# A change to a kernel

A Trainium2 kernel in raw Bass. Each change is traced through the code before it is run; then its result is given, and at the end why.

## The inputs

From the reference program:

~~~python
D_MODEL = 1024
BATCH = 1
SEQ = 256
DEPTH = 2
N_A = DEPTH // 2
N_B = DEPTH - N_A
N_DENSE = (DEPTH + 1) // 2
N_MOE = DEPTH // 2
HEAD_DIM = 128
N_HEADS_A = D_MODEL // HEAD_DIM
N_KV_HEADS_A = 2
GROUP_A = N_HEADS_A // N_KV_HEADS_A
N_IDX_HEADS = 8
IDX_DIM = 64
MAX_TOPK = 256
N_HEADS_B = D_MODEL // HEAD_DIM
ROPE_THETA = 500000.0
ROT_FRAC = 4
Q_BLOCK = 128
NORM_EPS = 1e-6
D_FF = 2816
N_EXPERTS = 8
TOP_K_EXPERTS = 2
A_Q = N_HEADS_A * HEAD_DIM
A_K = N_KV_HEADS_A * HEAD_DIM
A_V = N_KV_HEADS_A * HEAD_DIM
A_QI = N_IDX_HEADS * IDX_DIM
A_KI = IDX_DIM
A_WI = N_IDX_HEADS
A_IN = A_Q + A_K + A_V + A_QI + A_KI + A_WI
A_SPLITS = (A_Q, A_Q + A_K, A_Q + A_K + A_V, A_Q + A_K + A_V + A_QI, A_Q + A_K + A_V + A_QI + A_KI)
KV_B = 2 * N_HEADS_B * HEAD_DIM
kernel_name = "yoco_dsa_stickbreaking_moe_block"
_drawn_inputs = setup_inputs
def setup_inputs(seed: int = 0) -> dict:
    key = jax.random.key(seed)
    ks = iter(jax.random.split(key, 32))
    def w(shape, fan_in):
        return jax.random.normal(next(ks), shape, jnp.float32) * (fan_in ** -0.5)
    def gain(shape):
        return 1.0 + 0.02 * jax.random.normal(next(ks), shape, jnp.float32)
    return {
        "x": jax.random.normal(next(ks), (BATCH, SEQ, D_MODEL), jnp.float32),
        "a_norm_w": gain((N_A, D_MODEL)),
        "a_w_in": w((N_A, D_MODEL, A_IN), D_MODEL),
        "a_q_norm_w": gain((N_A, HEAD_DIM)),
        "a_k_norm_w": gain((N_A, HEAD_DIM)),
        "a_w_out": w((N_A, A_Q, D_MODEL), A_Q),
        "kv_norm_w": gain((D_MODEL,)),
        "kv_w": w((D_MODEL, KV_B), D_MODEL),
        "b_norm_w": gain((N_B, D_MODEL)),
        "b_w_q": w((N_B, D_MODEL, N_HEADS_B * HEAD_DIM), D_MODEL),
        "b_w_out": w((N_B, N_HEADS_B * HEAD_DIM, D_MODEL), N_HEADS_B * HEAD_DIM),
        "ffn_norm_w": gain((DEPTH, D_MODEL)),
        "dense_w_gate_up": w((N_DENSE, D_MODEL, 2 * D_FF), D_MODEL),
        "dense_w_down": w((N_DENSE, D_FF, D_MODEL), D_FF),
        "moe_router_w": w((N_MOE, D_MODEL, N_EXPERTS), D_MODEL),
        "moe_w_gate_up": w((N_MOE, N_EXPERTS, D_MODEL, 2 * D_FF), D_MODEL),
        "moe_w_down": w((N_MOE, N_EXPERTS, D_FF, D_MODEL), D_FF),
    }
def setup_inputs(seed=0):
    import zlib
    import numpy as np
    out = dict(_drawn_inputs(seed))
    spreads = {}
    factors = {'a_q_norm_w': 3.475, 'a_k_norm_w': 3.697, 'kv_norm_w': 2.736, 'b_norm_w': 3.362}
    for name, (base, spread) in spreads.items():
        noise = np.random.default_rng([zlib.crc32(name.encode()), seed]).standard_normal(out[name].shape)
        drawn = base * np.exp(spread * noise) if base else spread * noise
        out[name] = __import__('jax').numpy.asarray(drawn.astype(out[name].dtype))
    for name, factor in factors.items():
        out[name] = (out[name] * factor).astype(out[name].dtype)
    return out
~~~

## The kernel

This version passes the check below. Parts that the changes do not touch are left out, as marked.

~~~python
import concourse.bass as bass
from concourse import mybir
from concourse.alu_op_type import AluOpType as ALU
from contextlib import ExitStack
P = 128
TOK = 256
NT = TOK // P
DM = 1024
KD = DM // P
HD = 128
NH = 8
NKV = 2
GROUP = NH // NKV
IH, ID = 8, 64
# ... lines 15 to 18 left out
FSTEP = 256
STEPS = F // FSTEP
NEXP = 8
SLOTS = 96
CHUNKS = -(-TOK // SLOTS)
JOBS = NEXP * CHUNKS
RING = 4
EPS = 1e-6
SCALE = HD ** -0.5
NOT_CAUSAL = -1.0e38
TAKEN = -2.0e38
# ... lines 30 to 41 stand in the diff
            moe_w_gate_up, moe_w_down, consts, out):
    f32, f32r, i32 = mybir.dt.float32, mybir.dt.float32r, mybir.dt.int32
    ACT = mybir.ActivationFunctionType
    AX = mybir.AxisListType
    ctx = ExitStack()
    with ctx:
        def sb(name, shape, dt=f32):
            return ctx.enter_context(nc.sbuf_tensor(name, shape, dt))
        def sem(name):
            return ctx.enter_context(nc.semaphore(name))
        up_ring = sb("up_ring", [P, RING, 4096])
        dn_ring = sb("dn_ring", [P, RING, 2048])
        up_hi = sb("up_hi", [P, 2, 2048], f32r)
        up_lo = sb("up_lo", [P, 2, 2048], f32r)
        dn_hi = sb("dn_hi", [P, 2, DM], f32r)
        dn_lo = sb("dn_lo", [P, 2, DM], f32r)
        cst = sb("cst", [P, K_END])
# ... lines 59 to 63 left out
        hid_hi = sb("hid_hi", [P, 512], f32r)
        hid_lo = sb("hid_lo", [P, 512], f32r)
        router_hi = sb("router_hi", [P, KD * NEXP], f32r)
        router_lo = sb("router_lo", [P, KD * NEXP], f32r)
        work = sb("work", [P, 6 * 384])
# ... lines 69 to 76 left out
        qk_rs = sb("qk_rs", [P, 3, NT, GROUP])
        w_idx = sb("w_idx", [P, NT, IH])
        top8 = sb("top8", [P, NT, 8])
        soft = sb("soft", [P, 3, NT * NH])
        rt = sb("rt", [P, 10, NT, NEXP])
# ... lines 82 to 91 stand in the diff
        def proj(c, cols):
            return u[:, :, c:c + cols] if c < DM else pj_rest[:, :, c - DM:c - DM + cols]
        scratch = dn_ring[:, :, :].rearrange("p s c -> p (s c)")
# ... lines 95 to 119 left out
        absz = [two_heads(work[:, 768 * j:768 * j + 768]) for j in range(2)]
        neg = absz
        lb = [two_heads(u_flat[:, 768 * j:768 * j + 768]) for j in range(2)]
        lk = [two_heads(v) for v in (work[:, 1536:2304], take(768))]
        d_silu = work[:, 0:1024].rearrange("p (b f c) -> p b f c", b=2, f=2)
# ... lines 125 to 132 stand in the diff
        route_T = work[0:NEXP, 0:TOK]
        m_y = q_flat[0:SLOTS, 0:DM]
# ... lines 135 to 144 stand in the diff
        first_in = sem("first_in")
        up_in = [sem(f"up_in{s}") for s in range(RING)]
        dn_in = [sem(f"dn_in{s}") for s in range(RING)]
        up_h, up_l, up_used = sem("up_h"), sem("up_l"), sem("up_used")
        dn_h, dn_l, dn_used = sem("dn_h"), sem("dn_l"), sem("dn_used")
        router_h, router_l = sem("router_h"), sem("router_l")
        nw_ps, nw_done = sem("nw_ps"), sem("nw_done")
        h_done = sem("h_done")
        sumsq, ms_done, root_done, rs_done, u_done = (sem(n) for n in ("sumsq", "ms_done", "root_done", "rs_done", "u_done"))
        uT_ps, uT_h, uT_l = sem("uT_ps"), sem("uT_h"), sem("uT_l")
        proj_ps, proj_sb = sem("proj_ps"), sem("proj_sb")
        idx_roped, idx_T, idx_T_sb = sem("idx_roped"), sem("idx_T"), sem("idx_T_sb")
        idx_qk, rel_done = sem("idx_qk"), sem("rel_done")
        qk_ms, qk_root, qk_rstd, qk_scaled, qk_roped = (sem(n) for n in ("qk_ms", "qk_root", "qk_rstd", "qk_scaled", "qk_roped"))
        qk_T, qk_T_sb = sem("qk_T"), sem("qk_T_sb")
        logits_ps, rowmax_done, exp_done, prob_done = sem("logits_ps"), sem("rowmax_done"), sem("exp_done"), sem("prob_done")
        probT_ps, probT_sb = sem("probT_ps"), sem("probT_sb")
        o_ps, o_h, o_l = sem("o_ps"), sem("o_h"), sem("o_l")
        res_ps = sem("res_ps")
        dve_chain = sem("dve_chain")
        silu_done, hid_raw, hid_h, hid_l = sem("silu_done"), sem("hid_raw"), sem("hid_h"), sem("hid_l")
        bk_sb, bq_sb = sem("bk_sb"), sem("bq_sb")
        z_ps, z_log, keep_raw, keep_done = sem("z_ps"), sem("z_log"), sem("keep_raw"), sem("keep_done")
        after_ps, expo_done, stick_raw, stick_done = sem("after_ps"), sem("expo_done"), sem("stick_raw"), sem("stick_done")
        v_ps, v_sb = sem("v_ps"), sem("v_sb")
        routeT_ps, routeT_sb = sem("routeT_ps"), sem("routeT_sb")
        route_ps, route_top, route_exp, sel_done = sem("route_ps"), sem("route_top"), sem("route_exp"), sem("sel_done")
        rank_ps, jobs_known = sem("rank_ps"), sem("jobs_known")
        e_silu, e_raw, e_hT, e_hT_h, e_hT_l = sem("e_silu"), sem("e_raw"), sem("e_hT"), sem("e_hT_h"), sem("e_hT_l")
        e_y_act, e_y_dve = sem("e_y_act"), sem("e_y_dve")
# ... lines 175 to 180 stand in the diff
        def ffn_up(s):
            return up_ring[:, s, :].rearrange("p (k g c) -> p k g c", k=KD, g=2)
        def ffn_dn(s):
# ... lines 184 to 194 left out
        def job_dn_arrived(i, k):
            last = max(n for n in range(STEPS) if n % RING == (STEPS + i) % RING)
            return job_arrived(STEPS, i, k, dn_arrived(last), 1)
        def job_free(first, i, k):
            last_user = i - RING if i >= RING else max(range(i, STEPS, RING)) - STEPS
# ... lines 200 to 209 stand in the diff
            return ring[:, n % 2, 0:cols]
        def raw_piece(n, cols=512):
            return up_ring[:, (n // 2) % RING, 4 * cols * (n % 2):4 * cols * (n % 2 + 1)]
# ... lines 213 to 215 left out
        def _(sp):
            for t in range(NT):
                sp.dma_start(h[:, t, :], x[0, P * t:P * t + P, :]).then_inc(x_in, 16)
            sp.dma_start(cst[:, :], consts).then_inc(consts_in, 16)
            sp.dma_start(norm_rows[KD * NORM_B:KD * NORM_B + KD, :], b_norm_w[0].rearrange("(k c) -> k c", c=P))\
              .then_inc(rows_in, 16)
            def columns(n, w, c0, cols=512):
                if n >= RING:
                    sp.wait_ge(up_l, 2 * (n - RING + 1))
                src = w.rearrange("(k p) c -> p k c", p=P)[:, :, c0:c0 + cols]
# ... lines 226 to 236 left out
            for i in range(STEPS + DN_LATE):
                if i < STEPS:
                    n = T_DENSE + i
                    sp.wait_ge(up_l, 2 * (n - RING + 1))
                    for g in range(2):
                        sp.dma_start(ffn_up(n % RING)[:, :, g, :], dup[:, :, g, FSTEP * i:FSTEP * (i + 1)])\
                          .then_inc(up_in[n % RING], 16)
                m = i - DN_LATE
                if m == 0:
                    sp.wait_ge(o_ps, 2)
                if m >= RING:
                    sp.wait_ge(dn_l, 2 * (m - RING + 1))
                if m >= 0:
                    sp.dma_start(ffn_dn(m % RING), ddn[:, 2 * m:2 * m + 2, :]).then_inc(dn_in[m % RING], 16)
            for first, w, c0 in ((T_BQ, b_w_q[0], 0), (T_BK, kv_w, 0), (T_BV, kv_w, DM), (T_BO, b_w_out[0], 0)):
                for j in range(2):
                    columns(first + j, w, c0 + 512 * j)
            eup = moe_w_gate_up[0].rearrange("e (k p) (g c) -> e p k g c", p=P, g=2)
# ... lines 255 to 263 stand in the diff
                sp.dma_start(ffn_dn(s), src.rearrange("e p b n -> (e p) b n")).then_inc(dn_in[s], 16)
            for i in range(RING):
                sp.wait_ge(up_l, 2 * (T_MOE + i - RING + 1))
                expert_up(i, 0)
                m = i - DN_LATE
                if m == 0:
                    sp.wait_ge(o_ps, 4)
                if m >= 0:
                    sp.wait_ge(dn_l, 2 * (STEPS + m - RING + 1))
                    expert_dn(m, 0)
            def job(k, e, next_e, last=False):
                for i in range(RING, STEPS + RING):
# ... lines 276 to 279 left out
                    if m < STEPS or not last:
                        sp.wait_ge(dn_l, job_free(STEPS, m % STEPS, k + m // STEPS))
# ... lines 282 to 284 left out
            sp.wait_ge(jobs_known, 1)
            last_job = sp.value_load(n_last_job[0:1, 0:1], min_val=NEXP - 1, max_val=JOBS - 1)
            with sp.If(last_job > NEXP - 1):
                for c in range(1, CHUNKS):
                    job(c * NEXP - 1, NEXP - 1, 0)
                    with sp.Fori(0, NEXP - 1) as e:
# ... lines 291 to 299 stand in the diff
                src = h if n in (0, 3) else u
                for t in range(NT):
                    if n == 0:
                        pe.wait_ge(x_in, 16 * NT)
                    elif n == 3:
# ... lines 305 to 312 left out
            def product(ps, a_hi, a_lo, b_hi, b_lo, start, stop, shared=False):
                pe.matmul(ps, a_hi, b_hi, start=start, stop=False, skip_group_check=shared)
                pe.matmul(ps, a_hi, b_lo, start=False, stop=False, skip_group_check=shared)
                return pe.matmul(ps, a_lo, b_hi, start=False, stop=stop, skip_group_check=shared)
            def token_columns(n, t, ps, cols=512):
                hi, lo = (buffer(b, n, 4 * cols).rearrange("p (k c) -> p k c", k=4) for b in (up_hi, up_lo))
# ... lines 319 to 323 left out
            def residual_product(n0, first_bank):
                for n in range(2 * n0, 2 * n0 + 4):
                    half = n // 2 - n0
# ... lines 327 to 336 left out
            def project(j, halves=(0, 1)):
                cols = IN_COLS[j][1]
# ... lines 339 to 364 left out
            def index_scores(t, heads, first_bank):
                keys = P * (t + 1)
                for n, i in enumerate(heads):
                    part = slice(ID * (i % 2), ID * (i % 2) + ID)
# ... lines 369 to 473 left out
            def sticks_after(j):
# ... lines 475 to 477 left out
                for i in range(2):
                    ps, src = bank[4 + i], lk[j % 2][:, i, :]
# ... lines 480 to 524 left out
            routed = rt[:, 5]
            pe.matmul(bank[0][:, 0:8], before, routed[:, 0, :], start=True, stop=True)
            pe.matmul(bank[0][:, 8:16], ones, routed[:, 0, :], start=True, stop=False)
            pe.matmul(bank[0][:, 8:16], before, routed[:, 1, :], start=False, stop=True)
# ... lines 529 to 607 stand in the diff
                for i in range(FIRST, STEPS + FIRST):
                    iteration(k, i, last)
# ... lines 610 to 612 left out
            with pe.Fori(0, NEXP - 1) as k:
                job(k)
            pe.wait_ge(jobs_known, 1)
            last_job = pe.value_load(n_last_job[0:1, 0:1], min_val=NEXP - 1, max_val=JOBS - 1)
            with pe.If(last_job > NEXP - 1):
# ... lines 618 to 626 stand in the diff
                n = KD * w.shape[0]
                act.dma_start(norm_rows[KD * r:KD * r + n, :], w.rearrange("l (k c) -> (l k) c", c=P)).then_inc(rows_in, 16)
# ... lines 629 to 631 left out
            def copy(out_, in_, scale=1.0):
                return act.activation(out_, in_, ACT.Copy, scale=scale)
            def up_piece(n):
                if n == 0:
                    act.wait_ge(first_in, 16)
                elif n % 2 == 0 or n == 1:
                    act.wait_ge(up_in[(n // 2) % RING], up_arrived(n // 2))
                if n >= 2:
                    act.wait_ge(up_used, n - 1)
                cols = piece_cols(n)
# ... lines 642 to 682 left out
            def proj_copy(j):
                c, cols = IN_COLS[j]
# ... lines 685 to 709 left out
            def relu_scores(n):
                act.wait_ge(idx_qk, n + 1)
                for odd in range(2):
                    ps = bank[(4, 6, 0)[n] + odd]
                    if n == 0:
                        dst, src = rel0[:, odd:8:2, :], ps.rearrange("p (i s) -> p i s", i=4)
# ... lines 716 to 772 left out
            for i in range(STEPS):
# ... lines 774 to 779 left out
                gate = pair[i % 2][:, :].rearrange("p (f c) -> p f c", f=2)[:, :, 0:TOK]
# ... lines 781 to 858 left out
            def gathered(k):
                act.wait_ge(e_u, k + 1)
                act.wait_ge(up_used, job_piece(T_MOE, 0, 0, k))
                copy(m_u_hi, m_u).then_inc(e_u_h, 1)
            def dn_step(k, i):
                for p in range(2):
                    if p == 0:
# ... lines 866 to 885 stand in the diff
                    if i < STEPS or not last:
                        up_half(k, i, p)
                    if i == STEPS and p == 0 and not last:
# ... lines 889 to 903 stand in the diff
                    iteration(k, i, last)
            gathered(0)
            for i in range(1, FIRST):
                iteration(0, i)
            with act.Fori(0, NEXP - 1) as k:
                job(k)
            act.wait_ge(jobs_known, 1)
            last_job = act.value_load(n_last_job[0:1, 0:1], min_val=NEXP - 1, max_val=JOBS - 1)
# ... lines 912 to 916 left out
        def _(pool):
# ... lines 918 to 920 left out
            def mask_keep(j):
                pool.wait_ge(keep_raw, j + 1)
                pool.tensor_tensor(diagonal(lk[j % 2]), diagonal(lk[j % 2]), mask, ALU.mult).then_inc(keep_done, 1)
            def mask_stick(j):
                pool.wait_ge(stick_raw, j + 1)
                v = diagonal(att[:, 2 * j:2 * j + 2, :])
                pool.tensor_tensor(v, v, mask, ALU.mult).then_inc(stick_done, 1)
            pool.wait_ge(consts_in, 16)
            mask_keep(0)
            mask_keep(1)
            mask_stick(0)
            mask_keep(2)
            mask_stick(1)
# ... lines 934 to 939 stand in the diff
            def mark(ins):
                marks[0] += 1
                ins.then_inc(dve_chain, 1)
# ... lines 943 to 955 left out
            def up_piece(n):
                cols = piece_cols(n)
# ... lines 958 to 1081 left out
            for g in range(3):
# ... lines 1083 to 1085 left out
                for b in range(2):
                    part = prob[:, b * n // 2:(b + 1) * n // 2, :]
# ... lines 1088 to 1108 left out
            for i in range(STEPS):
# ... lines 1110 to 1115 left out
                up = pair[i % 2][:, :].rearrange("p (f c) -> p f c", f=2)[:, :, TOK:2 * TOK]
# ... lines 1117 to 1120 left out
                dve.tensor_tensor(d_lo, d_raw[:, i % 2], d_hi.bitcast(f32), ALU.subtract).then_inc(hid_l, 1)
                dn_piece(2 * i + 1)
            dve.wait_ge(dn_used, 2 * STEPS)
            for half in range(2):
                for t in range(NT):
                    c = slice(512 * half, 512 * half + 512)
                    dve.tensor_tensor(h[:, t, c], h[:, t, c], bank[4 + 2 * t + half], ALU.add).then_inc(h_done, 1)
# ... lines 1128 to 1130 left out
            up_piece(n)
            uT_part(2, NORM_B)
            for m in range(1, 5):
                up_piece(n + m)
            uT_part(3, NORM_KV)
            up_piece(n + 5)
            for j in range(2):
                dve.wait_ge(up_used, 2 * (T_BQ + j + 1))
                dve.tensor_copy(q_T[:, 4 * j:4 * j + 4, :], pair[j][:, :].rearrange("p (i t) -> p i t", i=4)).then_inc(bq_sb, 1)
            for m in range(6, 10):
                up_piece(n + m)
            def both_banks(ps):
# ... lines 1143 to 1172 left out
            def up_half(k, i, p):
                dve.wait_ge(up_h, job_piece(T_MOE, i, p + 1, k))
                dve.tensor_tensor(buffer(up_lo, p, 2048), raw_piece(2 * (T_MOE + i % STEPS) + p),
# ... lines 1176 to 1184 stand in the diff
            wide = [P, NT, NEXP]
            for t in range(NT):
                last = rstd(3, t)
# ... lines 1188 to 1197 left out
            first, second = top8[:, :, 0:1], top8[:, :, 1:2]
# ... lines 1199 to 1218 left out
            def pick(j):
                for t in range(NT):
                    last = dve.tensor_scalar(m_pick[:, t, :], slot_no, slot_of[:, t, bass.ds(j, 1)], None, ALU.is_equal)
                last.then_inc(e_pick, 1)
            slots = [dve.tensor_scalar(slot_of[:, :, NEXP * c:NEXP * (c + 1)], rank, NO_SLOT - SLOTS * c, None, ALU.add)
                     for c in range(CHUNKS)]
            reads(mark(slots[-1]))
            pick(0)
            for c in range(CHUNKS):
                dve.tensor_copy(gate_of[:, :, 1 + NEXP * c:1 + NEXP * (c + 1)], gate)
# ... lines 1229 to 1234 stand in the diff
                w = nw[:, KD * NORM_F1:KD * (NORM_F1 + 1)].rearrange("p (b j) -> p b j", b=2).unsqueeze(3)\
                    .to_broadcast([P, 2, 4, SLOTS])
                src = pair[2][:, :].rearrange("p (b c) -> p b c", b=2)[:, :, 0:4 * SLOTS].rearrange("p b (j c) -> p b j c", j=4)
                dve.tensor_tensor(m_u.rearrange("p (b j c) -> p b j c", b=2, j=4), src, w, ALU.mult).then_inc(e_u, 1)
            def gathered_lo(k):
# ... lines 1240 to 1293 stand in the diff
            dve.wait_ge(jobs_known, 1)
            up_half(0, 0, 0)
            up_half(0, 0, 1)
# ... lines 1297 to 1300 left out
            with dve.Fori(0, NEXP - 1) as k:
                job(k)
            last_job = dve.value_load(n_last_job[0:1, 0:1], min_val=NEXP - 1, max_val=JOBS - 1)
            with dve.If(last_job > NEXP - 1):
# ... lines 1305 to 1312 stand in the diff
    r = np.arange(P)
    c[:, K_ID:K_ID + P] = np.eye(P)
    c[:, K_BEFORE:K_BEFORE + P] = r[:, None] < r[None, :]
    c[:, K_AFTER:K_AFTER + P] = r[:, None] > r[None, :]
    c[:, K_ONES:K_ONES + P] = 1.0
# ... lines 1318 to 1323 stand in the diff
        c[:, k:k + 32] = fn(angle).reshape(NT, P, 16).transpose(1, 0, 2).reshape(P, 32)
    return c
# ... lines 1326 to 1340 left out
~~~

## The check

Each version is built for the chip and then run in the instruction-level simulator with its race detector on. The run must end, and the outputs must be finite and agree with the reference within bounds. A version can fail by a data race, a semaphore race, a deadlock, NaN or inf, wrong values, a read of memory that it has not written, or a refusal by the build. The simulator fills memory that was never written with NaN and refuses most reads of bytes that still belong to an earlier tile.

## Change 1, to the kernel above

~~~diff
--- before.py
+++ after.py
@@ -30,12 +30,13 @@
 MASKED = -1.0e30
 NO_SLOT = -1.0e4
 K_ID, K_BEFORE, K_AFTER, K_ONES, K_IMASK, K_SLOT, K_COS, K_SIN = 0, 128, 256, 384, 512, 768, 864, 896
-K_EPS = 928
-K_END = 929
+K_EPS, K_ROW = 928, 929
+K_END = 945
 NORM_A, NORM_F0, NORM_F1, NORM_KV, NORM_B = range(5)
 T_IN, T_OUT, T_DENSE = 0, 5, 7
 T_BQ, T_BK, T_BV, T_BO = T_DENSE + STEPS, T_DENSE + STEPS + 2, T_DENSE + STEPS + 4, T_DENSE + STEPS + 6
 T_MOE = T_BO + 2
+GROUPS = (STEPS + 1) // 2
 IN_COLS = [(C_QI, 512), (C_KI, 72), (C_K, 512), (0, 512), (512, 512)]
 def program(nc, x, a_norm_w, a_w_in, a_q_norm_w, a_k_norm_w, a_w_out, kv_norm_w, kv_w, b_norm_w,
             b_w_q, b_w_out, ffn_norm_w, dense_w_gate_up, dense_w_down, moe_router_w,
@@ -82,10 +83,15 @@
         slot_of = sb("slot_of", [P, NT, JOBS + 1])
         gate_of = sb("gate_of", [P, NT, JOBS + 1])
         n_last_job = sb("n_last_job", [P, 1], i32)
+        rows_f = sb("rows_f", [P, 8, NT, NEXP])
+        rows_i = sb("rows_i", [P, 2, NT], i32)
+        tick = sb("tick", [1, 1])[:, :]
+        y_rows = nc.dram_tensor("y_rows", (JOBS * SLOTS, DM), f32, kind="Internal").ap()
         ident, before, after = cst[:, K_ID:K_ID + P], cst[:, K_BEFORE:K_BEFORE + P], cst[:, K_AFTER:K_AFTER + P]
         ones, imask = cst[:, K_ONES:K_ONES + P], cst[:, K_IMASK:K_IMASK + 2 * P]
         eps = cst[:, K_EPS:K_EPS + 1]
         slot_no = cst[:, K_SLOT:K_SLOT + SLOTS]
+        expert_row = cst[:, K_ROW:K_ROW + NT * NEXP].rearrange("p (t e) -> p t e", t=NT)
         cos = cst[:, K_COS:K_COS + 32].rearrange("p (t f) -> p t f", t=NT)
         sin = cst[:, K_SIN:K_SIN + 32].rearrange("p (t f) -> p t f", t=NT)
         pj_rest = work[:, 0:NT * (A_IN - DM)].rearrange("p (t c) -> p t c", t=NT)
@@ -125,8 +131,7 @@
         d_raw = work[:, 1024:2048].rearrange("p (b f c) -> p b f c", b=2, f=2)
         d_hi = hid_hi[:, :].rearrange("p (f c) -> p f c", f=2)
         d_lo = hid_lo[:, :].rearrange("p (f c) -> p f c", f=2)
-        m_silu = work[0:SLOTS, 0:768].rearrange("p (b c) -> p b c", b=3)
-        m_raw = work[0:SLOTS, 768:1536].rearrange("p (b c) -> p b c", b=3)
+        m_hid = work[0:SLOTS, 0:1024].rearrange("p (b c) -> p b c", b=2)
         m_pick = work[:, 1536:1536 + NT * SLOTS].rearrange("p (t c) -> p t c", t=NT)
         m_pickT = work[0:SLOTS, 1792:1792 + TOK]
         q_flat = q_T[:, :, :].rearrange("p h t -> p (h t)")
@@ -135,10 +140,12 @@
         m_u = q_flat[:, DM:DM + KD * SLOTS]
         m_u_hi = uT_hi[:, :, :].rearrange("p k t -> p (k t)")[:, 0:KD * SLOTS]
         m_u_lo = uT_lo[:, :, :].rearrange("p k t -> p (k t)")[:, 0:KD * SLOTS]
-        m_hT_hi = hid_hi[:, 0:4 * SLOTS].rearrange("p (b f c) -> p b f c", b=2, f=2)
-        m_hT_lo = hid_lo[:, 0:4 * SLOTS].rearrange("p (b f c) -> p b f c", b=2, f=2)
+        m_hT_hi = hid_hi[:, 0:4 * SLOTS].rearrange("p (f c) -> p f c", f=4)
+        m_hT_lo = hid_lo[:, 0:4 * SLOTS].rearrange("p (f c) -> p f c", f=4)
+        y_first = u
+        y_second = up_ring[:, (T_MOE + 7) % RING, 0:NT * DM].rearrange("p (t c) -> p t c", t=NT)
         pair = [ctx.enter_context(nc.psum_tensor(f"pair{i}", [P, 1024], f32)) for i in range(4)]
-        step_bank = (0, 1, 7)
+        tile_bank = (0, 1, 7)
         bank = [pair[i // 2][:, 512 * (i % 2):512 * (i % 2) + 512] for i in range(8)]
         consts_in, x_in, rows_in, qkw_in, router_in = (sem(n) for n in
             ("consts_in", "x_in", "rows_in", "qkw_in", "router_in"))
@@ -175,6 +182,10 @@
         e_pick, e_pickT, e_pickT_sb = sem("e_pick"), sem("e_pickT"), sem("e_pickT_sb")
         e_gather, e_u, e_u_h, e_u_l = sem("e_gather"), sem("e_u"), sem("e_u_h"), sem("e_u_l")
         e_scatter, e_added, out_done = sem("e_scatter"), sem("e_added"), sem("out_done")
+        y_out, y_saved = sem("y_out"), sem("y_saved")
+        y_in_first = [sem(f"y_in_first{t}") for t in range(NT)]
+        y_in_second = [sem(f"y_in_second{t}") for t in range(NT)]
+        row_step = sem("row_step")
         block = ctx.enter_context(nc.Block())
         def up_tile(n, cols=512):
             return up_ring[:, n % RING, 0:KD * cols].rearrange("p (k c) -> p k c", k=KD)
@@ -200,10 +211,18 @@
             return k * (2 * STEPS) + 2 * (first + last_user + 1)
         FIRST = 3
         DN_LATE = 2
-        def step_buffer(i):
-            return 2 if i % STEPS == STEPS - 1 else i % STEPS % 2
-        def last_step_in_buffer(i):
-            return max(j for j in range(-STEPS, i) if step_buffer(j) == step_buffer(i))
+        def tile_cols(i):
+            return 512 if i % STEPS < STEPS - 1 else FSTEP
+        def hidden_blocks(g):
+            return 4 if g % GROUPS < GROUPS - 1 else 2
+        def silu_group(i):
+            if i == STEPS + 1:
+                return GROUPS
+            return i // 2 if i % 2 and i <= STEPS else None
+        def hidden_group(i):
+            if i == STEPS + 2:
+                return GROUPS
+            return i // 2 - 1 if i % 2 == 0 and 2 <= i <= STEPS + 1 else None
         def job_piece(first, i, p, k):
             return k * (2 * STEPS) + (2 * (first + i) + p)
         def buffer(ring, n, cols):
@@ -255,9 +274,16 @@
             edn = moe_w_down[0].rearrange("e (b p) n -> e p b n", p=P)
             def expert_up(i, e):
                 s = (T_MOE + i) % RING
-                for g in range(2):
-                    src = eup[bass.ds(e, 1), :, :, g, FSTEP * i:FSTEP * (i + 1)]
-                    sp.dma_start(ffn_up(s)[:, :, g, :], src.rearrange("e p k c -> (e p) k c")).then_inc(up_in[s], 16)
+                if i < STEPS - 1:
+                    c = 512 * (i // 2)
+                    for part in range(2):
+                        src = eup[bass.ds(e, 1), :, 4 * part:4 * part + 4, i % 2, c:c + 512]
+                        sp.dma_start(up_tile(T_MOE + i)[:, 4 * part:4 * part + 4, :], src.rearrange("e p k c -> (e p) k c"))\
+                          .then_inc(up_in[s], 16)
+                else:
+                    for g in range(2):
+                        src = eup[bass.ds(e, 1), :, :, g, FSTEP * i:FSTEP * (i + 1)]
+                        sp.dma_start(ffn_up(s)[:, :, g, :], src.rearrange("e p k c -> (e p) k c")).then_inc(up_in[s], 16)
             def expert_dn(i, e):
                 s = (STEPS + i) % RING
                 src = edn[bass.ds(e, 1), :, 2 * i:2 * i + 2, :]
@@ -291,9 +317,11 @@
                         job(e + c * NEXP, e, e + 1)
             job(last_job, NEXP - 1, None, last=True)
             for t in range(NT):
-                sp.wait_ge(e_added, last_job * NT + (NT + t + 2))
-                sp.dma_start(out[0, P * t:P * t + P, :], h[:, t, :]).then_inc(out_done, 16)
-            sp.wait_ge(out_done, 16 * NT)
+                for half in range(2):
+                    c = slice(512 * half, 512 * half + 512)
+                    sp.wait_ge(e_added, 2 * t + half + 1)
+                    sp.dma_start(out[0, P * t:P * t + P, c], h[:, t, c]).then_inc(out_done, 16)
+            sp.wait_ge(out_done, 16 * 2 * NT)
         @block.tensor
         def _(pe):
             def uT_blocks(n):
@@ -529,79 +557,76 @@
             pe.matmul(bank[0][:, 16:24], ones, routed[:, 0, :], start=True, stop=False)
             pe.matmul(bank[0][:, 16:24], ones, routed[:, 1, :], start=False, stop=True).then_inc(rank_ps, 1)
             def gather(j):
-                pe.wait_ge(e_pick, j * 2 + 1)
+                pe.wait_ge(e_pick, j + 1)
                 for b in range(KD):
                     for t in range(NT):
                         c = SLOTS * (b % 4)
                         mm = pe.matmul(bank[4 + b // 4][:, c:c + SLOTS], u[:, t, P * b:P * b + P], m_pick[:, t, :],
                                        start=(t == 0), stop=(t == NT - 1))
                 mm.then_inc(e_gather, 1)
-            def scatter(k, t):
-                if t == 0:
-                    pe.wait_ge(e_y_act, k + 1)
-                    pe.wait_ge(e_y_dve, k + 1)
-                    pe.wait_ge(e_pickT_sb, k + 1)
-                else:
-                    pe.wait_ge(e_added, k * NT + 2)
-                for half in range(2):
-                    c = slice(512 * half, 512 * half + 512)
-                    mm = pe.matmul(pair[2][:, c], m_pickT[:, P * t:P * t + P], m_y[:, c], start=True, stop=True)
-                mm.then_inc(e_scatter, 1)
-            def expert_up(k, i):
-                for p in range(2):
-                    pe.wait_ge(up_l, job_piece(T_MOE, i, p + 1, k))
-                    if i % STEPS == 0 and p == 0:
-                        pe.wait_ge(e_u_l, k + (i // STEPS + 1))
-                    if i >= 2 and p == 0:
-                        if i == STEPS - 1:
-                            pe.wait_ge(e_pickT_sb, k + 2)
-                        else:
-                            pe.wait_ge(e_raw, k * STEPS + (last_step_in_buffer(i) + 1))
-                    hi, lo = (buffer(b, p, 2048).rearrange("p (k c) -> p k c", k=4) for b in (up_hi, up_lo))
-                    for j in range(4):
-                        c = slice(SLOTS * (4 * p + j), SLOTS * (4 * p + j + 1))
-                        mm = product(bank[step_bank[step_buffer(i)]][0:SLOTS, :], m_u_hi[:, c], m_u_lo[:, c],
-                                     hi[:, j, :], lo[:, j, :], p == 0 and j == 0, p == 1 and j == 3)
-                    mm.then_inc(up_used, 1)
-            def hidden_T(k, i):
-                pe.wait_ge(e_raw, k * STEPS + (i + 1))
-                if i > 0:
-                    pe.wait_ge(e_hT_l, k * STEPS + i)
-                for f in range(2):
-                    mm = pe.transpose(bank[6][:, SLOTS * f:SLOTS * f + SLOTS], m_raw[:, step_buffer(i), P * f:P * f + P],
+            def tile_free(k, i):
+                tile = i % STEPS
+                seen = GROUPS * (i // STEPS)
+                if tile == 0:
+                    pe.wait_ge(e_raw, k * GROUPS + (seen - 1))
+                elif tile == 1:
+                    pe.wait_ge(e_raw, k * GROUPS + seen)
+                elif tile >= 3 and tile % 2 == 1:
+                    pe.wait_ge(e_silu, k * GROUPS + (seen + tile // 2))
+                elif tile >= 4:
+                    pe.wait_ge(e_raw, k * GROUPS + (seen + tile // 2 - 1))
+            def expert_up(k, i, p):
+                pe.wait_ge(up_l, job_piece(T_MOE, i, p + 1, k))
+                if i % STEPS == 0 and p == 0:
+                    pe.wait_ge(e_u_l, k + (i // STEPS + 1))
+                if i >= 3 and p == 0:
+                    tile_free(k, i)
+                hi, lo = (buffer(b, p, 2048).rearrange("p (k c) -> p k c", k=4) for b in (up_hi, up_lo))
+                for j in range(4):
+                    c = slice(SLOTS * (4 * p + j), SLOTS * (4 * p + j + 1))
+                    mm = product(bank[tile_bank[i % STEPS % 3]][0:SLOTS, :], m_u_hi[:, c], m_u_lo[:, c],
+                                 hi[:, j, :], lo[:, j, :], p == 0 and j == 0, p == 1 and j == 3)
+                mm.then_inc(up_used, 1)
+            def hidden_T(k, g):
+                pe.wait_ge(e_raw, k * GROUPS + (g + 1))
+                if g > 0:
+                    pe.wait_ge(e_hT_l, k * GROUPS + g)
+                for f in range(hidden_blocks(g)):
+                    mm = pe.transpose(bank[6][:, SLOTS * f:SLOTS * f + SLOTS], m_hid[:, g % GROUPS % 2, P * f:P * f + P],
                                       ident[0:SLOTS, 0:SLOTS])
                 mm.then_inc(e_hT, 1)
             def expert_dn(k, i):
                 for f in range(2):
                     pe.wait_ge(dn_l, job_piece(STEPS, i, f + 1, k))
                     if f == 0:
-                        pe.wait_ge(e_hT_l, k * STEPS + (i + 1))
+                        pe.wait_ge(e_hT_l, k * GROUPS + (GROUPS * (i // STEPS) + i % STEPS // 2 + 1))
                     if i % STEPS == 0 and f == 0:
                         pe.wait_ge(e_y_act, k + (i // STEPS + 1))
                         pe.wait_ge(e_y_dve, k + (i // STEPS + 1))
+                    block_f = 2 * (i % STEPS % 2) + f
                     for half in range(2):
                         c = slice(512 * half, 512 * half + 512)
-                        mm = product(pair[1][0:SLOTS, c], m_hT_hi[:, i % STEPS % 2, f, :], m_hT_lo[:, i % STEPS % 2, f, :],
+                        mm = product(pair[1][0:SLOTS, c], m_hT_hi[:, block_f, :], m_hT_lo[:, block_f, :],
                                      buffer(dn_hi, f, DM)[:, c], buffer(dn_lo, f, DM)[:, c],
                                      i % STEPS == 0 and f == 0, i % STEPS == STEPS - 1 and f == 1)
                     mm.then_inc(dn_used, 1)
             def iteration(k, i, last=False):
-                if i < STEPS or not last:
-                    expert_up(k, i)
-                if i == 3:
-                    scatter(k, 0)
-                if i == 5:
-                    scatter(k, 1)
-                if i == 6:
-                    pe.wait_ge(e_pick, k * 2 + 2)
+                up, g = i < STEPS or not last, hidden_group(i)
+                if up:
+                    expert_up(k, i, 0)
+                if g is not None and (g < GROUPS or not last):
+                    hidden_T(k, g)
+                if up:
+                    expert_up(k, i, 1)
+                if i == 6 and last:
+                    pe.wait_ge(e_pick, k + 2)
+                    pe.wait_ge(e_u, k + 1)
                     for t in range(NT):
-                        mm = pe.transpose(bank[7][0:SLOTS, P * t:P * t + P], m_pick[:, t, :], ident)
+                        mm = pe.transpose(bank[5][0:SLOTS, P * t:P * t + P], m_pick[:, t, :], ident)
                     mm.then_inc(e_pickT, 1)
                 if i == 8 and not last:
-                    pe.wait_ge(e_added, k * NT + 3)
+                    pe.wait_ge(e_u, k + 1)
                     gather(k + 1)
-                if i >= 1 and (i - 1 < STEPS or not last):
-                    hidden_T(k, i - 1)
                 if i >= DN_LATE and (i - DN_LATE < STEPS or not last):
                     expert_dn(k, i - DN_LATE)
             def job(k, last=False):
@@ -618,9 +643,14 @@
                 with pe.Fori(NEXP - 1, JOBS - 1) as k:
                     job(k)
             job(last_job, last=True)
-            pe.wait_ge(e_added, last_job * NT + (NT + 1))
-            scatter(last_job + 1, 0)
-            scatter(last_job + 1, 1)
+            pe.wait_ge(e_pickT_sb, 1)
+            for half in range(2):
+                pe.wait_ge((e_y_act, e_y_dve)[half], last_job + 2)
+                c = slice(512 * half, 512 * half + 512)
+                pe.matmul(pair[2][:, c], m_pickT[:, 0:P], m_y[:, c], start=True, stop=True).then_inc(e_scatter, 1)
+            for half in range(2):
+                c = slice(512 * half, 512 * half + 512)
+                pe.matmul(pair[0][:, c], m_pickT[:, P:TOK], m_y[:, c], start=True, stop=True).then_inc(e_scatter, 1)
         @block.scalar
         def _(act):
             for r, w in ((NORM_A, a_norm_w), (NORM_F0, ffn_norm_w), (NORM_KV, kv_norm_w.unsqueeze(0))):
@@ -866,20 +896,18 @@
                         act.wait_ge(dn_in[(STEPS + i % STEPS) % RING], job_dn_arrived(i % STEPS, k + i // STEPS))
                     act.wait_ge(dn_used, job_piece(STEPS, i, p - 1, k))
                     copy(buffer(dn_hi, p, DM), ffn_dn((STEPS + i % STEPS) % RING)[:, p, :]).then_inc(dn_h, 1)
-            def silu_step(k, i):
-                b = step_buffer(i)
-                act.wait_ge(up_used, job_piece(T_MOE, i, 2, k))
-                if i >= 2 and b < 2:
-                    act.wait_ge(e_raw, k * STEPS + (last_step_in_buffer(i) + 1))
-                act.activation(m_silu[:, b], bank[step_bank[b]][0:SLOTS, 0:FSTEP], ACT.Silu).then_inc(e_silu, 1)
-            def hidden_step(k, i):
-                act.wait_ge(e_hT, k * STEPS + (i + 1))
-                if i >= 2:
-                    act.wait_ge(dn_used, job_piece(STEPS, i - (1 if i == STEPS else 2), 2, k))
-                copy(m_hT_hi[:, i % STEPS % 2], bank[6][:, 0:2 * SLOTS].rearrange("p (f c) -> p f c", f=2)).then_inc(e_hT_h, 1)
+            def silu_step(k, g):
+                act.wait_ge(up_used, job_piece(T_MOE, STEPS * (g // GROUPS) + 2 * (g % GROUPS), 2, k))
+                cols = tile_cols(STEPS * (g // GROUPS) + 2 * (g % GROUPS))
+                act.activation(m_hid[:, g % GROUPS % 2, 0:cols], bank[tile_bank[2 * (g % GROUPS) % 3]][0:SLOTS, 0:cols],
+                               ACT.Silu).then_inc(e_silu, 1)
+            def hidden_step(k, g):
+                act.wait_ge(e_hT, k * GROUPS + (g + 1))
+                n = hidden_blocks(g)
+                copy(m_hT_hi[:, 0:n, :], bank[6][:, 0:n * SLOTS].rearrange("p (f c) -> p f c", f=n)).then_inc(e_hT_h, 1)
             def result(k):
                 act.wait_ge(dn_used, job_piece(STEPS, STEPS, 0, k))
-                act.wait_ge(e_scatter, k * NT + 3)
+                act.wait_ge(y_saved, k + 1)
                 copy(m_y[:, 0:512], bank[2][0:SLOTS, :]).then_inc(e_y_act, 1)
             def iteration(k, i, last=False):
                 for p in range(2):
@@ -889,15 +917,17 @@
                         gathered(k + 1)
                 if i == STEPS + 2:
                     result(k)
-                if i >= 1 and (i - 1 < STEPS or not last):
-                    silu_step(k, i - 1)
+                g = silu_group(i)
+                if g is not None and (g < GROUPS or not last):
+                    silu_step(k, g)
                 if i >= DN_LATE and (i - DN_LATE < STEPS or not last):
-                    hidden_step(k, i - DN_LATE)
                     dn_step(k, i - DN_LATE)
-                if i == 7:
-                    act.wait_ge(e_pickT, k + 1)
-                    act.wait_ge(e_scatter, k * NT + 3)
-                    copy(m_pickT, bank[7][0:SLOTS, 0:TOK]).then_inc(e_pickT_sb, 1)
+                g = hidden_group(i)
+                if g is not None and (g < GROUPS or not last):
+                    hidden_step(k, g)
+                if i == 7 and last:
+                    act.wait_ge(e_pickT, 1)
+                    copy(m_pickT, bank[5][0:SLOTS, 0:TOK]).then_inc(e_pickT_sb, 1)
             def job(k, last=False):
                 act.activation(one_out[:, :], ones[0:1, 0:1], ACT.Silu)
                 for i in range(FIRST, STEPS + FIRST):
@@ -934,6 +964,64 @@
             mask_keep(3)
             mask_stick(2)
             mask_stick(3)
+            steps = [0]
+            def then_next(ins):
+                steps[0] += 1
+                ins.then_inc(row_step, 1)
+                pool.wait_ge(row_step, steps[0])
+            def folded(v):
+                for n in (4, 2, 1):
+                    then_next(pool.tensor_tensor(v[:, :, 0:n], v[:, :, 0:n], v[:, :, n:2 * n], ALU.add))
+                return v[:, :, 0:1]
+            pool.memset(tick, 0.0).then_inc(y_saved, 1)
+            pool.wait_ge(jobs_known, 1)
+            rank, routed, gate, misc = rt[:, 3], rt[:, 5], rt[:, 7], rt[:, 9]
+            row, second, first_row, second_row, gate1, gate2, kept, spare = (rows_f[:, j] for j in range(8))
+            then_next(pool.tensor_tensor(row, rank, expert_row, ALU.add))
+            for c in range(1, CHUNKS):
+                then_next(pool.tensor_scalar(spare, rank, SLOTS * c - NO_SLOT, float((NEXP - 1) * SLOTS), ALU.is_ge, ALU.mult))
+                then_next(pool.tensor_tensor(row, row, spare, ALU.add))
+            then_next(pool.tensor_scalar(second, second, 2.0, None, ALU.is_ge))
+            then_next(pool.tensor_tensor(second, second, routed, ALU.mult))
+            then_next(pool.tensor_tensor(spare, routed, second, ALU.subtract))
+            then_next(pool.tensor_tensor(first_row, row, spare, ALU.mult))
+            then_next(pool.tensor_tensor(second_row, row, second, ALU.mult))
+            then_next(pool.tensor_tensor(gate1, gate, spare, ALU.mult))
+            then_next(pool.tensor_tensor(gate2, gate, second, ALU.mult))
+            first_row, second_row, gate1, gate2 = (folded(v) for v in (first_row, second_row, gate1, gate2))
+            then_next(pool.tensor_scalar(spare[:, 0, 0:1], misc[:, 0, 6:7], float(SLOTS), float((NEXP - 1) * SLOTS) - NO_SLOT,
+                                         ALU.mult, ALU.add))
+            then_next(pool.tensor_scalar(kept[:, :, 0:1], second_row, spare[:, 0, 0:1], None, ALU.is_lt))
+            then_next(pool.tensor_tensor(gate2, gate2, kept[:, :, 0:1], ALU.mult))
+            then_next(pool.tensor_tensor(second_row, second_row, first_row, ALU.subtract))
+            then_next(pool.tensor_tensor(second_row, second_row, kept[:, :, 0:1], ALU.mult))
+            then_next(pool.tensor_tensor(second_row, second_row, first_row, ALU.add))
+            then_next(pool.tensor_scalar(rows_i[:, 0, :].unsqueeze(2), first_row, NO_SLOT, None, ALU.add))
+            then_next(pool.tensor_scalar(rows_i[:, 1, :].unsqueeze(2), second_row, NO_SLOT, None, ALU.add))
+            def save(k):
+                pool.wait_ge(e_y_act, k + 2)
+                pool.wait_ge(e_y_dve, k + 2)
+                pool.dma_start(y_rows[bass.ds(k * SLOTS, SLOTS), :], m_y).then_inc(y_out, 16)
+                pool.wait_ge(y_out, 16 * k + 16)
+                pool.tensor_tensor(tick, tick, tick, ALU.mult).then_inc(y_saved, 1)
+            with pool.Fori(0, NEXP - 1) as k:
+                save(k)
+            last_job = pool.value_load(n_last_job[0:1, 0:1], min_val=NEXP - 1, max_val=JOBS - 1)
+            with pool.If(last_job > NEXP - 1):
+                with pool.Fori(NEXP - 1, JOBS - 1) as k:
+                    save(k)
+            pool.wait_ge(e_gather, last_job + 1)
+            pool.tensor_tensor(tick, tick, tick, ALU.mult).then_inc(y_saved, 1)
+            pool.wait_ge(y_saved, last_job + 2)
+            pool.tensor_tensor(tick, tick, tick, ALU.mult)
+            for t in range(NT):
+                pool.indirect_dma_start(y_first[:, t, :], None, y_rows, bass.IndirectOffsetOnAxis(rows_i[:, 0, t:t + 1], 0))\
+                    .then_inc(y_in_first[t], 16)
+            pool.wait_ge(up_l, job_piece(T_MOE, 7, 2, last_job))
+            pool.tensor_tensor(tick, tick, tick, ALU.mult)
+            for t in range(NT):
+                pool.indirect_dma_start(y_second[:, t, :], None, y_rows, bass.IndirectOffsetOnAxis(rows_i[:, 1, t:t + 1], 0))\
+                    .then_inc(y_in_second[t], 16)
         @block.vector
         def _(dve):
             marks = [0]
@@ -1176,9 +1264,8 @@
                                   buffer(up_hi, p, 2048).bitcast(f32), ALU.subtract).then_inc(up_l, 1)
             dve.memset(m_y[:, 0:512], 0.0).then_inc(e_y_act, 1)
             dve.memset(m_y[:, 512:1024], 0.0).then_inc(e_y_dve, 1)
-            dve.memset(m_pickT, 0.0).then_inc(e_pickT_sb, 1)
-            dve.memset(slot_of[:, :, JOBS:JOBS + 1], NO_SLOT).then_inc(e_scatter, 1)
-            dve.memset(gate_of[:, :, 0:1], 0.0).then_inc(e_added, 1)
+            dve.memset(slot_of[:, :, JOBS:JOBS + 1], NO_SLOT)
+            dve.memset(gate_of[:, :, 0:1], 0.0)
             uT_part(4, NORM_F1)
             lg, gt, eq, rank, fits, routed, ex, gate = (rt[:, j] for j in range(8))
             misc = rt[:, 9]
@@ -1229,6 +1316,8 @@
             reads(mark(dve.tensor_reduce(misc[:, 0, 5:6], bank[0][:, 2 * NEXP:3 * NEXP], AX.X, ALU.max)))
             reads(mark(dve.tensor_scalar(misc[:, 0, 6:7], misc[:, 0, 5:6], float(SLOTS), float(JOBS - NEXP),
                                          ALU.is_gt, ALU.mult)))
+            for t in range(NT):
+                dve.tensor_tensor_scan(rows_f[:, 1, t, :], ones[:, 0:NEXP], routed[:, t, :], 0.0, ALU.mult, ALU.add)
             dve.tensor_scalar(n_last_job[:, :], misc[:, 0, 6:7], float(NEXP - 1), None, ALU.add).then_inc(jobs_known, 1)
             def gathered(k):
                 dve.wait_ge(e_gather, k + 1)
@@ -1240,54 +1329,69 @@
                 dve.wait_ge(e_u, k + 1)
                 dve.wait_ge(e_u_h, k + 1)
                 dve.tensor_tensor(m_u_lo, m_u, m_u_hi.bitcast(f32), ALU.subtract).then_inc(e_u_l, 1)
+            def add_saved(rows_in, rows, which, t):
+                dve.wait_ge(rows_in[t], 16)
+                dve.scalar_tensor_tensor(h[:, t, :], rows[:, t, :], rows_f[:, which, t, 0:1], h[:, t, :], ALU.mult, ALU.add)
             def add_scattered(k, t):
-                dve.wait_ge(e_scatter, k * NT + (t + 2))
-                dve.wait_ge(e_added, k * NT + (t + 1))
-                dve.scalar_tensor_tensor(h[:, t, :], pair[2][:, :], gate_of[:, t, bass.ds(k, 1)], h[:, t, :],
-                                         ALU.mult, ALU.add).then_inc(e_added, 1)
+                for half in range(2):
+                    c = slice(512 * half, 512 * half + 512)
+                    dve.wait_ge(e_scatter, 2 * t + half + 1)
+                    dve.scalar_tensor_tensor(h[:, t, c], (pair[2], pair[0])[t][:, c], gate_of[:, t, bass.ds(k + 1, 1)], h[:, t, c],
+                                             ALU.mult, ALU.add).then_inc(e_added, 1)
             def dn_step(k, i):
                 for p in range(2):
                     dve.wait_ge(dn_h, job_piece(STEPS, i, p + 1, k))
                     dve.tensor_tensor(buffer(dn_lo, p, DM), ffn_dn((STEPS + i % STEPS) % RING)[:, p, :],
                                       buffer(dn_hi, p, DM).bitcast(f32), ALU.subtract).then_inc(dn_l, 1)
-            def hidden_step(k, i):
-                b = step_buffer(i)
-                dve.wait_ge(e_silu, k * STEPS + (i + 1))
-                dve.tensor_tensor(m_raw[:, b], m_silu[:, b], bank[step_bank[b]][0:SLOTS, FSTEP:2 * FSTEP], ALU.mult)\
-                   .then_inc(e_raw, 1)
-            def hidden_lo(k, i):
-                dve.wait_ge(e_hT_h, k * STEPS + (i + 1))
-                dve.tensor_tensor(m_hT_lo[:, i % STEPS % 2], bank[6][:, 0:2 * SLOTS].rearrange("p (f c) -> p f c", f=2),
-                                  m_hT_hi[:, i % STEPS % 2].bitcast(f32), ALU.subtract).then_inc(e_hT_l, 1)
+            def multiply_step(k, g):
+                tile = STEPS * (g // GROUPS) + 2 * (g % GROUPS)
+                cols = tile_cols(tile)
+                dve.wait_ge(e_silu, k * GROUPS + (g + 1))
+                if cols == 512:
+                    dve.wait_ge(up_used, job_piece(T_MOE, tile + 1, 2, k))
+                    up = bank[tile_bank[(tile + 1) % STEPS % 3]][0:SLOTS, 0:512]
+                else:
+                    up = bank[tile_bank[tile % STEPS % 3]][0:SLOTS, FSTEP:2 * FSTEP]
+                v = m_hid[:, g % GROUPS % 2, 0:cols]
+                dve.tensor_tensor(v, v, up, ALU.mult).then_inc(e_raw, 1)
+            def hidden_lo(k, g):
+                dve.wait_ge(e_hT_h, k * GROUPS + (g + 1))
+                n = hidden_blocks(g)
+                dve.tensor_tensor(m_hT_lo[:, 0:n, :], bank[6][:, 0:n * SLOTS].rearrange("p (f c) -> p f c", f=n),
+                                  m_hT_hi[:, 0:n, :].bitcast(f32), ALU.subtract).then_inc(e_hT_l, 1)
             def result(k):
                 dve.wait_ge(dn_used, job_piece(STEPS, STEPS, 0, k))
-                dve.wait_ge(e_scatter, k * NT + 3)
+                dve.wait_ge(y_saved, k + 1)
                 dve.tensor_copy(m_y[:, 512:1024], bank[3][0:SLOTS, :]).then_inc(e_y_dve, 1)
             def iteration(k, i, last=False):
+                g = hidden_group(i)
                 for p in range(2):
                     if i < STEPS or not last:
                         up_half(k, i, p)
                     if i == STEPS and p == 0 and not last:
                         gathered_lo(k + 1)
+                    if g is not None and p == 0 and g != GROUPS - 1 and (g < GROUPS or not last):
+                        multiply_step(k, g)
+                if i == STEPS:
+                    multiply_step(k, GROUPS - 1)
                 if i == STEPS + 2:
                     result(k)
-                if i >= 1 and (i - 1 < STEPS or not last):
-                    hidden_step(k, i - 1)
                 if i >= DN_LATE and (i - DN_LATE < STEPS or not last):
-                    hidden_lo(k, i - DN_LATE)
                     dn_step(k, i - DN_LATE)
-                if i == 4:
-                    add_scattered(k, 0)
-                if i == 5:
+                if g is not None and (g < GROUPS or not last):
+                    hidden_lo(k, g)
+                if i == 5 and last:
                     dve.wait_ge(e_gather, k + 1)
                     pick(k)
-                if i == 6:
-                    add_scattered(k, 1)
                 if i == 7 and not last:
-                    dve.wait_ge(e_pickT, k + 1)
+                    dve.wait_ge(e_gather, k + 1)
                     pick(k + 1)
                 if i == 9 and not last:
                     gathered(k + 1)
+                if last and i in (7, 8):
+                    add_saved(y_in_first, y_first, 4, i - 7)
+                if last and i in (10, 11):
+                    add_saved(y_in_second, y_second, 5, i - 10)
             def job(k, last=False):
                 for i in range(FIRST, STEPS + FIRST):
                     iteration(k, i, last)
@@ -1305,8 +1409,8 @@
                 with dve.Fori(NEXP - 1, JOBS - 1) as k:
                     job(k)
             job(last_job, last=True)
-            add_scattered(last_job + 1, 0)
-            add_scattered(last_job + 1, 1)
+            add_scattered(last_job, 0)
+            add_scattered(last_job, 1)
 def shape_constants():
     import numpy as np
     c = np.zeros((P, K_END), np.float32)
@@ -1318,6 +1422,7 @@
     c[:, K_IMASK + P:K_IMASK + 2 * P] = np.where(r[None, :] > r[:, None], np.float32(NOT_CAUSAL), np.float32(0))
     c[:, K_EPS] = EPS
     c[:, K_SLOT:K_SLOT + SLOTS] = np.arange(SLOTS)
+    c[:, K_ROW:K_ROW + NT * NEXP] = SLOTS * np.tile(np.arange(NEXP), NT)
     inv = np.float32(500000.0) ** (-np.arange(16, dtype=np.float32) * np.float32(2.0) / np.float32(32))
     angle = np.arange(TOK, dtype=np.float32)[:, None] * inv.astype(np.float32)[None, :]
     for k, fn in ((K_COS, np.cos), (K_SIN, np.sin)):
~~~

### Trace

1. Hunks in order.
   - Constants: `K_ROW`, `K_END` 945, `GROUPS` = 6 (STEPS 11).
   - Buffers: `rows_f`, `rows_i`, `tick`, DRAM `y_rows`. `m_hid` replaces `m_silu`/`m_raw`; `m_hT` becomes one four-block buffer; `y_first` aliases `u`; `y_second` aliases up_ring slot 33 % 4 = 1.
   - Semaphores: `y_out`, `y_saved`, `y_in_first/second`, `row_step`.
   - SP: gate and up tiles of 512 columns; output in halves.
   - PE: `tile_free`, grouped `hidden_T`, pick transpose to bank 5, scatter only after the last job.
   - ACT and DVE: grouped silu, multiply and hidden steps.
   - Pool: row arithmetic, `save(k)`, gathers of saved rows.
   - DVE: scans, `add_saved`, four `add_scattered` parts. Constants: row bases.

2. Weight layout. Tile i < 10 loads gate or up by `i % 2` at column 512·(i//2); tile 10 loads both at 2560. Two DMAs of 16 keep 32 per tile, and [k, 512] matches `raw_piece`. Down tile i covers hidden rows 256i; `block_f = 2*(i%11%2)+f` gives blocks 0..3 of group i//2, and tile 10 uses 0 and 1. This agrees.

3. Accumulator banks are 0,1,7 by tile % 3. Tile 3 enters bank 0 after tile 0's gate: `e_silu` ≥ 1. Tile 4 enters bank 1 after tile 1's up half: `e_raw` ≥ 1. Tile 6 needs tile 3's up: `e_raw` ≥ 2. Tile 10 needs tile 7's up: `e_raw` ≥ 4. Next job's tile 0 (i=11) needs tile 9: `seen-1` = 5. Tile 1 (i=12) needs tile 10: 6. Tile 2 (i=13) has no branch, but bank 7 held tile 8, gate of group 4, whose silu precedes the fifth `e_raw` already awaited at i=11. Closed.

4. Group schedule. Silu groups run at i=1,3,..,11 and group 6 at 12. Hidden groups run at 2,4,..,12 and group 6 at 13. DVE multiplies at the same i, except group 5 at i=11 by `if i == STEPS`. Prologue iterations 1, 2 match 12, 13. Each job yields six increments of `e_silu`, `e_raw`, `e_hT`, matching `k * GROUPS`.

5. Could `silu_step` overwrite `m_hid` while PE transposes group g-2? It waits for `up_used` of tile 2g; PE issued `hidden_T(g-2)` two iterations earlier, and matmuls complete in program order. For group 6, tile 11 comes after `hidden_T(4)` at i=10. Closed.

6. Could the single `m_hT_hi` be overwritten while down products read it? The `dn_used` wait is gone. Group g-1 is used at i=2g and 2g+1; `hidden_T(g)` comes at 2g+2, and ACT waits on its `e_hT`. Group 5 is used at i=12 and group 6 transposed at 13. Both come after on PE. Bank 6 is protected by `e_hT_l`.

7. Deadlock at an even i, say 10. PE tile 10 p0 needs `e_raw` 4, from DVE i=8. PE `hidden_T(4)` needs `multiply_step(4)`, after DVE `up_half(10,0)`, with silu 4 from ACT i=9. ACT `up_half(10,1)` needs only tile 9's pieces. ACT `dn_step(8)` needs products issued at PE i=9. DVE does `dn_step` before `hidden_lo`, which ACT also orders so. At i=12 PE needs `e_raw` 6, from DVE i=11. No cycle.

8. Picks. `pick(0)` gives e_pick 1; `pick(k+1)` at i=7 gives k+2, needed by `gather(k+1)` at i=8, with `e_u` ≥ k+1 freeing banks 4, 5. In the last job `pick(k)` rewrites the same columns after `e_gather` ≥ k+1, reaching k+2; PE transposes to bank 5 after `e_u`, and ACT copies on `e_pickT` 1. Final `e_pickT_sb` 1 is only ACT's, the memset's increment having gone.

9. Saving. `y_saved` is 1 after the memset and k+1 after save(k-1); `result(k)` waits for k+1. `save(k)` waits for `e_y_act`, `e_y_dve` ≥ k+2, then the full 16 on `y_out`. So `m_y` is not overwritten under the DMA. Final count is last_job+2, including the extra tick.

10. Rows. `slot_of = rank + NO_SLOT - 96c` implies routed `rank` carries +10000. Row = 96e + r + 672c equals (8c+e)·96 + r - 96c. The scan counts routed experts; ≥ 2 marks the second. Threshold is 96·(7+misc) + 10000, the last job's first row. Last job is 7 or 23, always expert 7, so a first expert never falls there; a second that does gets gate 0 and the first row. No unsaved row is fetched. `gate_of[last_job+1]` holds expert 7's gate. Values stay exact in fp32.

11. Aliases. `u` is overwritten after `e_gather` ≥ last_job+1, its last reader. Slot 1 is overwritten after `up_l` ≥ 68+22k, tile 7's last raw read; tiles 8, 9, 10 use slots 2, 3, 0 and the last job prefetches nothing. `rows_i` and the folded gates precede the DMAs through `row_step`.

12. Final scatter. `pair[2]` is free by `e_u` and `e_pickT_sb`. `pair[0]` is free because `hidden_T(5)` awaited the last `e_raw`. DVE reads one bank while PE fills another. `e_added` counts 1..4 match 2t+half+1. `h` adds at i=7/10 and 8/11 are separated by waits chained through later DVE increments.

13. `tick`. Each save's tick is ordered after the previous one through `result`. The tick after the `e_gather` wait can directly follow the last save's tick, and the tick after the `up_l` wait has no completion wait on the one before the first gathers. Is that a race? Both touch partition 0 only, served by one Q7 core; the Trainium skill's GPSIMD page describes the hazard for partitions that a different core wrote, and each core starts its next share after finishing its own. The value stays 0 and nothing consumes it. A small risk remains with a stricter detector.

14. Legality and space. Pool touches no PSUM; the gathers go from the GpSimd queue. Growth is about 600 bytes per partition; the full total cannot be formed, as allocations are left out.

15. Weighing: no certain fault appears. The riskiest new access is the gather into `y_second`, closed by `pool.wait_ge(up_l, job_piece(T_MOE, 7, 2, last_job))`; the unawaited ticks are the remaining doubt. The forecast is a pass.

Verdict before the run: it passes the check (chance of passing: 69 in 100).

### Result

The version failed with a data race.

~~~text
RaceCondition: Single-core race (core 0)
READ(tick) without proper synchronization with prior op WRITE(tick) which is Pool instruction #60, but this READ is only synchronized with Pool instructions through #58.
Prior Instruction I-7188 :  PL TensorTensor wait:S[y_out]>=R[Pool_tmp_7185] out=[dt.float32@tick_set:[[1, 1], [1, 1]]] in=[dt.float32@tick_set:[[1, 1], [1, 1]], dt.float32@tick_set:[[1, 1], [1, 1]]] op=AluOpType.mult  update:S[y_saved]++1
Current Instruction I-7231 :  PL TensorTensor wait:S[e_gather]>=R[Pool_tmp_7227] out=[dt.float32@tick_set:[[1, 1], [1, 1]]] in=[dt.float32@tick_set:[[1, 1], [1, 1]], dt.float32@tick_set:[[1, 1], [1, 1]]] op=AluOpType.mult  update:S[y_saved]++1
~~~

## Trying a fix

Step 13 found it: the tick after the `e_gather` wait (I-7231) reads `tick` as written by the last save (I-7188, Pool #60) with completions awaited only through #58. The tick behind the `up_l` wait has the same gap. Both need completion waits.

~~~diff
--- before.py
+++ after.py
@@ -1011,11 +1011,13 @@
                 with pool.Fori(NEXP - 1, JOBS - 1) as k:
                     save(k)
+            pool.wait_ge(y_saved, last_job + 1)
             pool.wait_ge(e_gather, last_job + 1)
             pool.tensor_tensor(tick, tick, tick, ALU.mult).then_inc(y_saved, 1)
             pool.wait_ge(y_saved, last_job + 2)
-            pool.tensor_tensor(tick, tick, tick, ALU.mult)
+            pool.tensor_tensor(tick, tick, tick, ALU.mult).then_inc(row_step, 1)
             for t in range(NT):
                 pool.indirect_dma_start(y_first[:, t, :], None, y_rows, bass.IndirectOffsetOnAxis(rows_i[:, 0, t:t + 1], 0))\
                     .then_inc(y_in_first[t], 16)
+            pool.wait_ge(row_step, steps[0] + 1)
             pool.wait_ge(up_l, job_piece(T_MOE, 7, 2, last_job))
             pool.tensor_tensor(tick, tick, tick, ALU.mult)
~~~

The memset and `last_job` saves bring `y_saved` to exactly `last_job + 1`, so the first new wait covers the last save's tick and can be met. The tick before the first gathers raises `row_step` to `steps[0] + 1`, awaited before the final tick. Every new wait counts only increments issued earlier by Pool, so no deadlock arises. The remaining risk is a fault in the gathers or the final sums, which the stopped run had not yet reached. Chance of passing: 77 in 100.

The patched version passed the check.

The run confirms that the waits on `y_saved` and `row_step` together satisfy the check and that the gathers and final sums hold. It does not show that the second wait was needed, since no run had it missing alone. The patch cures the fault with two completion waits on earlier Pool ticks, and keeps every tick and the whole change. The patched version was not run on a chip.

## Why change 1 failed

The deciding rule, which the message shows, is that Pool program order does not count as completion: a read of bytes that an earlier Pool instruction wrote needs a wait that counts that write or something ordered after it, or an explicit drain between the two. Nothing protected these lines before the change, because `tick` came with it.

A chip is likely unharmed (not run). The ticks start at partition 0 and use one element, so one Q7 core serves them, and the hazard on the Trainium skill's GPSIMD page concerns partitions that a different core wrote. The value is 0 either way and reaches no output.

The trace in hindsight. Step 13 named both pairs of ticks and asked whether they race, then kept them as a small risk because one Q7 core serves partition 0 and nothing consumes the value. That argues about harm on a chip, while the check also rejects a data race that no completion orders.

Counting `y_saved` would have decided the first pair. With `last_job` = 7 the last save's tick brings it to 8. `gather(7)` is issued in job 6 at i=8, before `result(6)` at i=13, and even `result(6)` waits only for 7. So the `e_gather` wait says nothing of that tick, and `pool.wait_ge(y_saved, last_job + 2)` stands after the read.

The second pair falls to the same rule: the tick before the first gathers carried no increment, so no wait could count it. It would likely have been reported next (not run alone).

Step 9 counted the final total correctly but did not ask which wait covered the last save's increment. The `then_next` helper, which waits on `row_step` after each instruction of the row arithmetic, showed in print that this part of the kernel does not rely on Pool order.

To carry over. When a Pool instruction reads bytes that an earlier Pool instruction wrote, find a semaphore wait that counts that write or something ordered after its completion, or an explicit drain between the two, the last loop trip included; a shared core or a harmless value does not satisfy the race detector.
